# A change to a kernel

A Trainium2 kernel in raw Bass. Each change is traced through the code before it is run; then its result is given, and at the end why.

## The inputs

From the reference program:

~~~python
D_MODEL = 2048
BATCH = 1
SEQ = 512
DEPTH = 1
N_META = 16
CHUNK = 64
N_HEADS_A = 8
HEAD_DIM_K = 128
HEAD_DIM_V = 128
QK_DIM = N_HEADS_A * HEAD_DIM_K
V_DIM = N_HEADS_A * HEAD_DIM_V
CONV_K = 4
POOL_WINDOWS = (2, 4, 8, 16)
N_POOL_GROUPS = 4
POOL_GROUP_DIM = 256
POOL_DIM = N_POOL_GROUPS * POOL_GROUP_DIM
FFN_DIM = -(-(8 * D_MODEL) // (3 * 256)) * 256
RMS_EPS = 1e-6
L2_EPS = 1e-6
IN_SIZES = (QK_DIM, QK_DIM, V_DIM, V_DIM, N_HEADS_A, N_HEADS_A, POOL_DIM, D_MODEL, D_MODEL)
IN_DIM = QK_DIM * 2 + V_DIM * 2 + N_HEADS_A * 2 + POOL_DIM + D_MODEL * 2
kernel_name = 'hybrid_gated_deltanet_multiscale_pool_block'
_drawn_inputs = setup_inputs
def setup_inputs(seed: int = 0) -> dict:
    key = jax.random.key(seed)
    ks = jax.random.split(key, 20)
    f32 = jnp.float32
    nrm = lambda k, shape, scale: jax.random.normal(k, shape, f32) * scale
    gain = lambda k, shape: 1.0 + 0.02 * jax.random.normal(k, shape, f32)
    dt_init = jnp.exp(jax.random.uniform(ks[5], (DEPTH, N_HEADS_A), f32, np.log(1e-3), np.log(1e-1)))
    return {
        'x': nrm(ks[0], (BATCH, SEQ, D_MODEL), 1.0),
        'meta_tokens': nrm(ks[1], (N_META, D_MODEL), 1.0),
        'norm_mix_w': gain(ks[2], (DEPTH, D_MODEL)),
        'w_in': nrm(ks[3], (DEPTH, D_MODEL, IN_DIM), D_MODEL ** -0.5),
        'conv_w': nrm(ks[4], (DEPTH, CONV_K, 2 * QK_DIM + V_DIM), CONV_K ** -0.5),
        'a_log': jnp.log(jax.random.uniform(ks[6], (DEPTH, N_HEADS_A), f32, 1.0, 16.0)),
        'dt_bias': dt_init + jnp.log(-jnp.expm1(-dt_init)),
        'o_norm_w': gain(ks[7], (DEPTH, HEAD_DIM_V)),
        'w_proj_a': nrm(ks[8], (DEPTH, V_DIM, D_MODEL), V_DIM ** -0.5),
        'pool_w': nrm(ks[9], (DEPTH, N_POOL_GROUPS, POOL_GROUP_DIM, POOL_GROUP_DIM), POOL_GROUP_DIM ** -0.5),
        'pool_scale': gain(ks[10], (DEPTH, POOL_DIM)),
        'w_proj_b': nrm(ks[11], (DEPTH, POOL_DIM, D_MODEL), POOL_DIM ** -0.5),
        'w_out': nrm(ks[12], (DEPTH, D_MODEL, D_MODEL), D_MODEL ** -0.5),
        'norm_ffn_w': gain(ks[13], (DEPTH, D_MODEL)),
        'w_ffn_gate': nrm(ks[14], (DEPTH, D_MODEL, FFN_DIM), D_MODEL ** -0.5),
        'w_ffn_up': nrm(ks[15], (DEPTH, D_MODEL, FFN_DIM), D_MODEL ** -0.5),
        'w_ffn_down': nrm(ks[16], (DEPTH, FFN_DIM, D_MODEL), FFN_DIM ** -0.5),
        'norm_final_w': gain(ks[17], (D_MODEL,)),
    }
def setup_inputs(seed=0):
    import zlib
    import numpy as np
    out = dict(_drawn_inputs(seed))
    spreads = {}
    factors = {'norm_mix_w': 3.821,
     'o_norm_w': 27.66,
     'pool_scale': 22.708,
     'norm_ffn_w': 14.935,
     'norm_final_w': 7.997}
    for name, (base, spread) in spreads.items():
        noise = np.random.default_rng([zlib.crc32(name.encode()), seed]).standard_normal(out[name].shape)
        drawn = base * np.exp(spread * noise) if base else spread * noise
        out[name] = __import__('jax').numpy.asarray(drawn.astype(out[name].dtype))
    for name, factor in factors.items():
        out[name] = (out[name] * factor).astype(out[name].dtype)
    return out
~~~

## The kernel

This version passes the check below. Parts that the changes do not touch are left out, as marked.

~~~python
from contextlib import ExitStack
from dataclasses import dataclass
import numpy as np
import concourse.bass as bass
from concourse import mybir
from concourse.alu_op_type import AluOpType as ALU
F32 = mybir.dt.float32
F32R = mybir.dt.float32r
ACT = mybir.ActivationFunctionType
AX = mybir.AxisListType
P = 128
META = 16
# ... lines 13 to 15 left out
D = 2048
# ... lines 17 to 32 left out
UNIT = 256
BLOCK = 512
# ... lines 35 to 43 left out
TT = SEQ // P
CH = SEQ // P
GH = 4
# ... lines 47 to 61 left out
UNITS = 2 * PAIRS
STEADY = 4
A11, A12, S2, S1, S3, S4, A22 = range(7)
OUT_KAPPA, DN_KAPPA = (4, 4), (2, 4, 4, 4, 4, 4)
OUT_UNITS, DN_UNITS = 2 * len(OUT_KAPPA), 2 * len(DN_KAPPA)
ORDER = ("b11", "b21", "t2", "t1", "t3", "b22", "t4")
LAST_ORDER = ("b11", "b21", "t1", "t2", "b22", "t3", "t4")
H_11, H_12, H_22, H_21 = range(4)
READ = dict(b11=H_11, b21=H_11, t2=H_12, t1=H_22, t3=H_22, b22=H_12, t4=H_21)
# ... lines 71 to 73 left out
SQ_H, SQ_F = TT + 1, TT + 1 + 2 * TT
STORED0, GATE0, MG_STORED = FREE["gates_stored"] + 16 * N_GATES, 16 * N_MERGE, 32 * N_MERGE
@dataclass
class Rows:
# ... lines 78 to 87 left out
    def units(self):
        return 2 * len(self.kappa)
    def first_pair(self, b):
        return sum(self.kappa[:b])
    def order(self, m):
        return LAST_ORDER if m == self.units() - 1 else ORDER
    def count(self, m, what):
        return 7 * m + self.order(m).index(what) + 1
OUT = Rows(OUT_KAPPA, (2, 2), G_OUT, G_OUT, 0, 0, (0,) * 6, (16,) * (TT + 1) + (0, 0), 0, 0)
DN = Rows(DN_KAPPA, (6, 2), HL0 + 4 * UNITS, USED0 + 7 * UNITS, 4 * OUT_UNITS, 7 * OUT_UNITS,
          tuple(n + 16 * len(range(i, 4 * OUT_UNITS, 6)) for i, n in enumerate(OUT.raw_before)),
          tuple(n + 32 * len(OUT_KAPPA) for n in OUT.act_before), 16 * 4, 32 * N_MERGE)
SEMAPHORES = """
rows_landed ab_landed small_landed consts_built rows_turned vectors_ready vectors_more x_squared x_rms_a x_rms
x_diag x_turned x_weighted x_hi x_lo x_lo_v h_summed hi_ready lo_ready chunk_used a_done a_copied conv_step
conv_done qkv_ready ab_hi ab_lo ab_product ab_copied ab_done logits_copied ab_vec ab_act meta_staged meta_pe
meta_vec meta_act meta_pool staged qkv_turned gates_summed q_squared k_squared norms_a norms_summed
norms_ready q_eps_ready sums_copied g_differenced g_masked decay_exp decay_ready last_differenced decays_small
nbeg_ready beta_k_ready vb_ready kd_factor kd_ready kk_done kq_done nt_ready pt_ready s_products rhs_ready
qs_ready n_turned z_masked z_ready z_kept z_product mask_ready x_ready v_copied v_ready vx_product vn_product
vn_ready o_product ds_product o_ready state_ready o_squared o_sum o_mean o_rms o_scaled o_turned o_stored
# ... lines 109 to 115 stand in the diff
    ctx = ExitStack()
    with ctx:
        S = {n: ctx.enter_context(nc.semaphore(n)) for n in SEMAPHORES}
        landed = [ctx.enter_context(nc.semaphore(f"weights_landed{i}")) for i in range(SLOTS)]
# ... lines 120 to 123 left out
        h_dram = nc.dram_tensor("h_dram", [P, 4, 2, 2, BLOCK], F32).ap()
        mg_dram = nc.dram_tensor("mg_dram", [2, 7, N_MERGE, P, UNIT], F32).ap()
        act_dram = nc.dram_tensor("act_dram", [2, 7, PAIRS, P, UNIT], F32).ap()
        gates_dram = nc.dram_tensor("gates_dram", [2 * D, SEQ], F32).ap()
        top = [(nc.sbuf_base + 63) // 64 * 64]
        def place(name, shape, dtype=F32, at=None):
            size = int(np.prod(shape[1:])) * 4
            offset = top[0] if at is None else at
            if at is None:
                top[0] += (size + 63) // 64 * 64
            return nc.alloc_sbuf_tensor_at(name, shape, dtype, offset=offset)
        raw_base = top[0]
# ... lines 136 to 147 left out
        rms = place("rms", [P, 16])
# ... lines 149 to 167 left out
        hn_at = top[0]
# ... lines 169 to 246 left out
        s_at = hn_at + 64
# ... lines 248 to 264 left out
        t2s = [place(f"t2_{i}", [P, HEADS, P], at=a) for i, a in enumerate(two_at)]
        lo_2s = [place(f"lo_2_{i}", [P, HEADS, P], F32R, at=a) for i, a in enumerate(two_at)]
        hi_2s = [place(f"hi_2_{i}", [P, HEADS, P], F32R, at=a + 4096) for i, a in enumerate(two_at)]
# ... lines 268 to 278 left out
        act_hl = [place(f"act_hl{i}", [P, 2, 4, UNIT], F32R, at=hn_at + i * 8192) for i in range(7)]
        t3_buf = place("t3_buf", [P, 4, BLOCK], at=hn_at + 7 * 8192)
        hq = place("hq", [P, 4, 2, 2, BLOCK], at=hn_at + 4 * 16384)
        ring_at = [(whi_at, whi_at + 8192), (wlo_at, ext_at), (hn_at + 6 * 16384, hn_at + 6 * 16384 + 8192)]
        dn_hi = [place(f"dn_hi{i}", [P, 4, BLOCK], F32R, at=a[0]) for i, a in enumerate(ring_at)]
        dn_lo = [place(f"dn_lo{i}", [P, 4, BLOCK], F32R, at=a[1]) for i, a in enumerate(ring_at)]
# ... lines 285 to 291 stand in the diff
        PS = ctx.enter_context(nc.psum_tensor("psum", [P, 8, 512], F32))
        def bank(i, heads=GH):
            return PS[:, i, :].rearrange("p (h c) -> p h c", h=4)[:, 0:heads, :]
        def after(engine, name, count, before=0):
            if not (isinstance(count, int) and count <= 0):
                engine.wait_ge(S[name], before + count)
        def half_of(units, group):
            return HL0 + 4 * (units - 1) + group + 1
        BUFFERS = {"out": (out_raw, out_hi, out_lo, out_t1, out_t3, out_act, h),
                   "dn": (dn_raw, dn_hi, dn_lo, t1_buf, t3_buf, act_hl, hq)}
        def rows_buffers(st):
            return BUFFERS["out" if st is OUT else "dn"]
# ... lines 304 to 309 stand in the diff
            return slice(first, first + BLOCK)
        def rows_bank(st, m, what):
            if what in ("t1", "b22"):
                return 4
            return st.b_bank[min(m, 1)] if what == "b21" else (0, 6)[m % 2]
        def rows_source(st, m, what):
            raws, _, _, t1, t3, _, _ = rows_buffers(st)
            return {"b11": rows_block(st, m, 0)[0], "t2": rows_block(st, m, 1)[0], "b21": rows_block(st, m, 2)[0],
                    "b22": rows_block(st, m, 3)[0], "t1": t1, "t4": t1, "t3": t3}[what]
        HALVES = ((H_11, H_12), (H_21, H_22))
        def h_of(buf, t, q):
            return buf[:, HALVES[t // 2][q // 2], t % 2, q % 2, :]
        def zb_bank(i):
            return PS[:, 2 + i % 6, :]
        def turn_bank(u, q):
            return bank(q if TT < u < TT + 3 else 4 + q)
# ... lines 326 to 344 left out
        ssf = small[:, 112:112 + 4 * TT]
# ... lines 346 to 360 left out
        out_v = out[0].rearrange("(t p) d -> p t d", p=P)
# ... lines 362 to 374 left out
        def _(sp):
# ... lines 376 to 382 left out
            for name, count in FREE.items():
                sp.sem_inc(S[name], count)
            load_x(0, meta_tokens, META)
            load_x(1, x_v[:, 0, :], P)
            sp.dma_start(rows_a[:, :], conv_w[0].rearrange("j (m p) -> (j m) p", p=P)).then_inc(S["rows_landed"], 16)
            at = 0
            for v, n in ((norm_mix_w[0], KT), (norm_ffn_w[0], KT), (pool_scale[0], HEADS), (o_norm_w[0], 1)):
                sp.dma_start(rows_b[at:at + n, :], v.rearrange("(m p) -> m p", p=P)).then_inc(S["rows_landed"], 16)
# ... lines 391 to 438 left out
            def h_load(st, np_, places):
                for c in places:
                    t0, j = ((0, 0), (0, 1), (2, 1), (2, 0))[c]
                    dst = rows_buffers(st)[6][:, c, :, np_, :]
                    src = x_v[:, t0:t0 + 2, dn_cols(np_, j)] if st is OUT else h_dram[:, c, :, np_, :]
                    sp.dma_start(dst, src).then_inc(S[HQ_LANDED[np_]], 16)
            def rows_loads(st):
                for m in range(st.units()):
                    if st is OUT and m == 0:
                        sp.wait_ge(S["lo_ready"], st.group + st.count(m, "b11"))
                        rows_load(st, 1, 2)
                        sp.wait_ge(S["dn_t"], st.sums + 4)
                        sp.wait_ge(S["lo_ready"], st.group + st.count(m, "t2"))
# ... lines 452 to 456 left out
                        sp.wait_ge(S["lo_ready"], st.group + st.count(m, "b22"))
                        rows_load(st, 2, 1)
                        continue
                    if m + 1 < st.units():
                        sp.wait_ge(S["lo_ready"], st.group + st.count(m, "b11"))
                        rows_load(st, m + 1, 2)
                    reload = m % 2 == 1 and m + 1 < st.units()
                    def reload_act(q):
                        if reload:
                            b = (m + 1) // 2
                            sp.wait_ge(S["chunk_used"], st.used + 7 * m + q + 1)
# ... lines 468 to 471 left out
                    if m + 1 < st.units():
                        sp.wait_ge(S["dn_t"], st.sums + 4 * m + 4)
                        sp.wait_ge(S["lo_ready"], st.group + st.count(m, "t2"))
# ... lines 475 to 479 left out
                    if m + 2 < st.units():
                        sp.wait_ge(S["lo_ready"], st.group + st.count(m, "b22"))
# ... lines 482 to 485 left out
            sp.wait_ge(S["chunk_used"], G_MERGE)
# ... lines 487 to 501 left out
            sp.wait_ge(S["chunk_used"], G_OUT - 2)
            h_load(OUT, 0, (H_11, H_12, H_22, H_21))
            sp.wait_ge(S["chunk_used"], G_OUT)
# ... lines 505 to 511 left out
            def ffn_load(j, g):
                v = (fg_v, fu_v)[g]
                cols = slice(UNIT * j, UNIT * (j + 1)) if isinstance(j, int) else bass.ds(UNIT * j, UNIT)
                for half in range(2):
                    rows = slice(HEADS * half, HEADS * (half + 1))
                    sp.dma_start(fraw[g][:, rows, :], v[:, rows, cols]).then_inc(ffn_landed[g], 16)
            sp.wait_ge(S["dn_t"], 4 * OUT_UNITS)
            sp.wait_ge(S["lo_ready"], G_OUT + OUT.count(OUT_UNITS - 1, "b21"))
            sp.wait_ge(S["chunk_used"], G_OUT + OUT.count(OUT_UNITS - 1, "b11"))
            ffn_load(0, 0)
            for c, what, sem in ((H_11, "b21", "gates_stored"), (H_12, "b22", "gates_stored"), (H_22, "t3", "h_stored"),
                                 (H_21, "t4", "h_stored")):
                sp.wait_ge(S["dn_read"], OUT.count(OUT_UNITS - 1, what))
# ... lines 525 to 535 left out
            rows_load(DN, 0, 0)
            rows_load(DN, 0, 1)
            sp.wait_ge(S["lo_ready"], half_of(UNITS, 3))
            rows_load(DN, 0, 2)
            rows_load(DN, 0, 3)
            sp.wait_ge(S["comb_stored"], MG_STORED + 32 * DN_KAPPA[0])
            for q, what in enumerate(ORDER):
                sp.wait_ge(S["chunk_used"], USED0 + 7 * (UNITS - 1) + min(q // 2 + 1, 4))
                act_load(DN, 0, what)
            sp.wait_ge(S["chunk_used"], USED0 + 7 * UNITS - 2)
            h_load(DN, 0, (H_11, H_12))
            sp.wait_ge(S["chunk_used"], USED0 + 7 * UNITS - 1)
            h_load(DN, 0, (H_22, H_21))
            h_load(DN, 1, (H_11, H_12, H_22, H_21))
            sp.wait_ge(S["chunk_used"], USED0 + 7 * UNITS)
            rows_load(DN, 1, 0)
            rows_load(DN, 1, 1)
            rows_loads(DN)
            sp.wait_ge(S["comb_stored"], MG_STORED + 32 * PAIRS)
            sp.dma_start(scalew[:, :], norm_final_w.partition_broadcast(P)).then_inc(S["rows_landed"], 16)
# ... lines 556 to 563 stand in the diff
            built = [0]
            def const(ins):
                built[0] += 1
                ins.then_inc(S["consts_built"], 1)
                pool.wait_ge(S["consts_built"], built[0])
            const(pool.memset(ident[:], 0.0))
            const(pool.affine_select(out=ident[:], in_=ident[:], compare_op=ALU.not_equal, fill=1.0, base=0,
# ... lines 571 to 574 left out
            def rms_of(u, rows, total, ready, count):
                pool.wait_ge(S[ready], count)
                pool.tensor_scalar(rms_a[0:rows, u:u + 1], total, 1.0 / D, RMS_EPS, ALU.mult, ALU.add) \
                    .then_inc(S["x_rms_a"], 1)
                pool.wait_ge(S["x_rms_a"], u + 1)
                pool.tensor_tensor(rms[0:rows, u:u + 1], rms_a[0:rows, u:u + 1], minus_half[0:rows, 0:1], ALU.pow) \
                    .then_inc(S["x_rms"], 1)
            def lo_quads(u, ybuf, cols, n):
# ... lines 583 to 634 left out
            def stage(n, hf):
# ... lines 636 to 644 left out
                for b, t0 in ((7, QT), (8, K_T), (6, VT)):
                    pool.tensor_copy(B[b][:], qkv[:, t0 + h0:t0 + h0 + GH, tok]).then_inc(S["staged"], 1)
# ... lines 647 to 693 left out
            for i in range(HEADS):
# ... lines 695 to 697 left out
                for l in range(g + 1):
                    s = 1 << l
                    dst = win[l % 2]
# ... lines 701 to 707 left out
            with pool.Fori(0, N_MERGE) as u:
                for m in range(2):
                    pool.wait_ge(S["yb_gated"], FREE["yb_gated"] + 2 * u + m + 1)
                    after(pool, "comb_stored", 32 * u)
                    dst = mg[:, (M_A11, M_A12)[m]:(M_A21, M_A22)[m] + 1, :]
# ... lines 713 to 718 left out
            for t in range(TT):
                pool.wait_ge(S["f_mean"], t + 1)
                pool.tensor_tensor(rms[:, 9 + t:10 + t], rms_a[:, 9 + t:10 + t], minus_half[:, 0:1], ALU.pow) \
                    .then_inc(S["f_rms"], 1)
        @block.scalar
        def _(act):
            def split(g, g_static, whi=whi, wlo=wlo):
                s = slot(g_static)
                if isinstance(g, int):
                    act.wait_ge(landed[s], 16 * (g // SLOTS + 1))
                    if g >= SLOTS:
                        act.wait_ge(S["chunk_used"], g - (SLOTS - 1))
                else:
                    act.wait_ge(landed[s], 4 * (g - g_static % SLOTS) + 16)
                    act.wait_ge(S["chunk_used"], g - (SLOTS - 1))
                act.activation(whi[s][:], raw[s][:], ACT.Copy).then_inc(S["hi_ready"], 1)
            def square_tile(u):
                rows = META if u == 0 else P
                act.wait_ge(x_landed[u], 16)
                if u > 0:
                    act.wait_ge(S["x_squared"], u)
                act.activation(x_junk[0:rows, :], xt[u][0:rows, :], ACT.Square, accum_out=ssq[0:rows, u:u + 1]) \
                    .then_inc(S["x_squared"], 1)
            def hi_quads(u, ybuf, cols, n):
                for q in range(4):
                    act.wait_ge(S["x_weighted"], 4 * u + q + 1)
                    act.activation(hn_hi[:, 4 * q:4 * q + 4, cols], ybuf[q][:, :, 0:n], ACT.Copy).then_inc(S["x_hi"], 1)
# ... lines 746 to 870 left out
            def z_unit(u, beside):
                for c in range(4):
                    beside(c)
                    if c == 3:
# ... lines 875 to 878 left out
                        for m in range(2):
                            act.wait_ge(S["z_y"], FREE["z_y"] + 2 * u + m + 1)
                            act.activation(tile_of(o_hi, 2 * u + m), zy[:, m, :], ACT.Copy).then_inc(S["z_hi"], 1)
                    split(G_Z + 4 * u + c + 4, c, *((whi_m, wlo_m) if isinstance(u, int) else (whi, wlo)))
            def zb_tiles(c):
                for i in range(2 * c, 2 * c + 2):
                    act.wait_ge(S["zb_y"], i + 1)
                    act.activation(zb_hi[:, i, :], zb_y[i % 2], ACT.Copy).then_inc(S["zb_hi"], 1)
# ... lines 887 to 889 left out
            def rows_split(st, m, what):
                x, k = st.count(m, what) - 1, st.kappa[m // 2]
                if what in ("b11", "b21", "b22"):
                    _, sem, count = rows_block(st, m, ("b11", "", "b21", "b22").index(what))
                    act.wait_ge(sem, count)
                else:
                    act.wait_ge(S["dn_t"], st.sums + 4 * m + ("t1", "t3", "t2", "t4").index(what) + 1)
                if x >= 3:
                    act.wait_ge(S["chunk_used"], st.used + x - 2)
                elif st is OUT:
                    act.wait_ge(S["chunk_used"], (G_MERGE, G_OUT, G_OUT)[x])
                else:
                    act.wait_ge(S["chunk_used"], USED0 + 7 * (UNITS - 1) + (2, 5, 7)[x])
                act.activation(rows_buffers(st)[1][x % 3][:, 0:k, :], rows_source(st, m, what)[:, 0:k, :], ACT.Copy) \
                    .then_inc(S["hi_ready"], 1)
            def merge_act(u, splits=True):
                for c in range(4):
                    if c == 3:
# ... lines 908 to 915 left out
                        act.activation(mg_hi[:], mg[:, 0:7, :], ACT.Copy, scale=0.5).then_inc(S["merged_hi"], 1)
# ... lines 917 to 920 left out
                for hl, src in enumerate((mg_hi, mg_lo)):
                    dst = mg_dram[hl, :, u] if isinstance(u, int) else \
                        mg_dram[hl, :, bass.ds(u, 1)].rearrange("c o p t -> (c o) p t")
                    act.dma_start(dst.rearrange("c p t -> p c t"), src[:].bitcast(F32)).then_inc(S["comb_stored"], 16)
# ... lines 925 to 928 left out
            def square_h(t, part):
                before, count = ((7 * (OUT_UNITS - 1), 0) if part == 0 else
                                 (0, OUT.count(OUT_UNITS - 1, ("b22", "t4")[t // 2])))
                act.wait_ge(S["dn_read"], before + count)
                act.wait_ge(S["x_squared"], SQ_H + squared[0])
                first = 2 * (t // 2)
                act.activation(h_junk[:], h[:, first:first + 2, t % 2, part, :], ACT.Square,
                               accum_out=ssq[:, 5 + 2 * t + part:6 + 2 * t + part]).then_inc(S["x_squared"], 1)
# ... lines 937 to 946 left out
            def split_a(j, g):
                n = 2 * j + g
                act.wait_ge(ffn_landed[g], GATE0 + 32 * j + 32)
                if isinstance(n, int) and n == 0:
                    act.wait_ge(S["chunk_used"], USED0 - 1)
                else:
                    act.wait_ge(S["chunk_used"], USED0 + 7 * n - 5)
                act.activation(hi_a[:], fraw[g][:, :, 0:P], ACT.Copy).then_inc(S["hi_ready"], 1)
            def split_2(n):
                act.wait_ge(S["t_done"], 3 * (n + 1) - 1)
                after(act, "chunk_used", 7 * n - 4, USED0)
                act.activation(two(hi_2s, n)[:], two(t2s, n)[:], ACT.Copy).then_inc(S["hi_ready"], 1)
            def split_b(n):
                act.wait_ge(S["t_done"], 3 * (n + 1) - 2)
                if isinstance(n, int) and n == 0:
                    act.wait_ge(S["chunk_used"], USED0 - 1)
                else:
                    act.wait_ge(S["chunk_used"], USED0 + 7 * n - 2)
                act.activation(hi_b[:].rearrange("p (a k) n -> p a k n", a=2), t13[:], ACT.Copy).then_inc(S["hi_ready"], 1)
            def split_c(n, g):
                act.wait_ge(S["t_done"], 3 * (n + 1) - 0)
                if isinstance(n, int) and n == 0:
                    act.wait_ge(S["chunk_used"], USED0 - 1)
                else:
                    act.wait_ge(S["chunk_used"], USED0 + 7 * n)
                act.activation(hi_c[:], fraw[g][:, :, P:UNIT], ACT.Copy).then_inc(S["hi_ready"], 1)
            def evict_p1(n, g):
                act.wait_ge(S["chunk_used"], USED0 + 7 * n + 1)
                after(act, "c_done", 3 * n - 1)
                act.activation(e0[:], PS[:, 3 * g, 0:UNIT], ACT.Copy).then_inc(S["evicted"], 1)
            def evict_u2(n, g):
                act.wait_ge(S["chunk_used"], USED0 + 7 * n + 3)
                after(act, "c_done", 3 * n)
                act.activation(e1[:], PS[:, 3 * g, 0:UNIT], ACT.Copy).then_inc(S["evicted"], 1)
            def evict_q5(n, g):
                act.wait_ge(S["chunk_used"], USED0 + 7 * n + 4)
                act.wait_ge(S["c_done"], 3 * n + 1)
                act.activation(e0[:], PS[:, 3 * g + 2, 0:UNIT], ACT.Copy).then_inc(S["evicted"], 1)
# ... lines 985 to 996 left out
            def silu(j):
                act.wait_ge(S["c_done"], 3 * (2 * j + 1) - 0)
                act.activation(sg[:, 0:3, :], sg[:, 0:3, :], ACT.Silu).then_inc(S["silu"], 1)
                act.wait_ge(S["chunk_used"], USED0 + 14 * j + 7)
                after(act, "comb_sum", 4 * j)
                act.activation(sg[:, C_21, :], PS[:, 0, 0:UNIT], ACT.Silu).then_inc(S["silu"], 1)
            def comb_high(j):
                act.wait_ge(S["comb_sum"], 4 * j + 4)
                act.wait_ge(S["comb_stored"], MG_STORED + 32 * j)
                act.activation(comb_hi[:], comb[:], ACT.Copy).then_inc(S["comb_hi"], 1)
            def comb_store(j):
# ... lines 1008 to 1010 left out
                for hl, src in enumerate((comb_hi, comb_lo)):
                    dst = act_dram[hl, :, pair] if isinstance(j, int) else \
                        act_dram[hl, :, pair].rearrange("c o p t -> (c o) p t")
                    act.dma_start(dst.rearrange("c p t -> p c t"), src[:].bitcast(F32)).then_inc(S["comb_stored"], 16)
# ... lines 1015 to 1030 left out
            for n, (c, t, kh) in enumerate(A_PIECES[0:4]):
                act.wait_ge(S["x_weighted"], 4 * (TT + 1 + t) + 2 * kh + 2)
                act.activation(s_piece(s_hi, c, t), y_piece(t, kh), ACT.Copy).then_inc(S["x_hi"], 1)
            for t in range(2, TT):
                square_h(t, 1)
            def s_high(c, source, count):
                act.wait_ge(S["s_sum"], count)
                act.activation(s_hi[c][:], source, ACT.Copy).then_inc(S["x_hi"], 1)
            def first_unit_act():
# ... lines 1040 to 1043 left out
                for c, t, kh in A_PIECES[4:6]:
                    act.activation(s_piece(s_hi, c, t), y_piece(t, kh), ACT.Copy).then_inc(S["x_hi"], 1)
# ... lines 1046 to 1056 left out
            pair_act(PAIRS - 1, False, True)
            last = PAIRS - 1
            for q, what in enumerate(ORDER):
                rows_split(DN, 0, what)
                if q == 2:
# ... lines 1062 to 1081 stand in the diff
                s = slot(g_static)
                dve.wait_ge(S["hi_ready"], g + 1)
                dve.tensor_tensor(wlo[s][:], raw[s][:], whi[s][:].bitcast(F32), ALU.subtract).then_inc(S["lo_ready"], 1)
            def diagonal(u, rows=P):
                dve.wait_ge(S["x_rms"], u + 1)
                dve.tensor_scalar(diag[u][0:rows, 0:rows], ident[0:rows, 0:rows], rms[0:rows, u:u + 1], None,
                                  ALU.mult).then_inc(S["x_diag"], 1)
            def weight_quads(u, ybuf, w, cols, n):
                for q in range(4):
# ... lines 1091 to 1093 left out
                    dve.tensor_tensor(ybuf[q][:, :, 0:n], bank(4 + q)[:, :, 0:n],
                                      w[:, 4 * q:4 * q + 4].unsqueeze(2).broadcast_to([P, 4, n]), ALU.mult) \
                        .then_inc(S["x_weighted"], 1)
                for q in range(2, 4):
                    dve.wait_ge(S["x_hi"], 4 * u + q + 1)
                    dve.tensor_tensor(hn_lo[:, 4 * q:4 * q + 4, cols], ybuf[q][:, :, 0:n],
                                      hn_hi[:, 4 * q:4 * q + 4, cols].bitcast(F32), ALU.subtract) \
# ... lines 1101 to 1162 left out
            def meta_dve():
                count = [0]
                def meta(ins):
                    count[0] += 1
                    ins.then_inc(S["meta_vec"], 1)
                    dve.wait_ge(S["meta_vec"], count[0])
# ... lines 1169 to 1212 left out
            def gdn_dve(n, hf):
# ... lines 1214 to 1235 left out
                dve.tensor_tensor(B[6][:], bank(2), heads_of(bh), ALU.mult).then_inc(S["vb_ready"], 1)
# ... lines 1237 to 1243 left out
                dve.tensor_tensor(B[5][:], bank(1), heads_of(ged_k), ALU.mult).then_inc(S["kd_ready"], 1)
# ... lines 1245 to 1247 left out
                dve.tensor_tensor(B[10][:], bank(2), B[9][:], ALU.mult).then_inc(S["nt_ready"], 1)
                dve.wait_ge(S["kq_done"], v + 1)
                dve.tensor_tensor(B[4][:], bank(3), B[9][:], ALU.mult).then_inc(S["pt_ready"], 1)
# ... lines 1251 to 1261 left out
                dve.tensor_tensor(XB[0][:], bank(0), mask_buf[0][:], ALU.mult).then_inc(S["x_ready"], 1)
# ... lines 1263 to 1341 left out
            def rows_sum(st, m, what):
                k, (t1, t3) = st.kappa[m // 2], (b[:, 0:st.kappa[m // 2], :] for b in rows_buffers(st)[3:5])
                b11, b12, b21, b22 = (rows_block(st, m, i) for i in range(4))
# ... lines 1345 to 1375 left out
            def rows_read(st, m, q):
                what = st.order(m)[q]
                dst = rows_buffers(st)[6][:, READ[what], :, m % 2, :]
                first = rows_bank(st, m, what)
                dve.wait_ge(S["chunk_used"], st.used + 7 * m + q + 1)
                dve.wait_ge(S[HQ_LANDED[m % 2]], st.hq_before + 16 * 4)
                if 7 * m + q > 0:
                    dve.wait_ge(S["dn_read"], st.read + 7 * m + q)
                dve.tensor_tensor(dst, dst, PS[:, first:first + 2, :], ALU.subtract if what in ("t2", "t3") else ALU.add) \
                    .then_inc(S["dn_read"], 1)
# ... lines 1386 to 1449 left out
            def sum_of_h(t):
                dve.wait_ge(S["x_squared"], SQ_H + TT + t + 1)
                dve.tensor_reduce(rms_a[:, TT + 1 + t:TT + 2 + t], ssq[:, 5 + 2 * t:7 + 2 * t], AX.X, ALU.add) \
                    .then_inc(S["h_summed"], 1)
            def t_pair(j, g):
# ... lines 1455 to 1458 left out
                else:
                    dve.wait_ge(S["chunk_used"], USED0 + 7 * n - 2)
# ... lines 1461 to 1535 left out
            def c_11(j, g):
# ... lines 1537 to 1539 left out
                dve.wait_ge(S["chunk_used"], USED0 + 7 * n + 2)
                dve.wait_ge(S["evicted"], 3 * n + 1)
                dve.tensor_tensor((sg, comb)[g][:, C_11, :], e0[:], PS[:, 3 * g + 1, 0:UNIT], ALU.add).then_inc(S["c_done"], 1)
# ... lines 1543 to 1560 left out
            def up_products(j):
                dve.wait_ge(S["silu"], 2 * (j + 1) - 1)
                dve.wait_ge(S["c_done"], 6 * j + 6)
                dve.tensor_tensor(comb[:, 0:3, :], comb[:, 0:3, :], sg[:, 0:3, :], ALU.mult).then_inc(S["ay_done"], 1)
                dve.wait_ge(S["silu"], 2 * (j + 1) - 0)
                dve.wait_ge(S["chunk_used"], USED0 + 14 * j + 14)
                dve.tensor_tensor(sg[:, C_21, :], sg[:, C_21, :], PS[:, 3, 0:UNIT], ALU.mult).then_inc(S["ay_done"], 1)
                dve.wait_ge(S["ay_done"], 2 * (j + 1) - 1)
                dve.wait_ge(S["ay_done"], 2 * (j + 1) - 0)
# ... lines 1570 to 1578 left out
            def unit_dve(j, g, last=False, begun=False, begin=lambda: None, beside=lambda: None):
                n = 2 * j + g
                dst = (sg, comb)[g]
# ... lines 1582 to 1589 left out
                dve.wait_ge(S["chunk_used"], USED0 + 7 * n + 5)
                dve.wait_ge(S["evicted"], 3 * n + 3)
                dve.tensor_tensor(dst[:, C_22, :], e0[:], PS[:, 3 * g, 0:UNIT], ALU.subtract).then_inc(S["c_done"], 1)
# ... lines 1593 to 1595 left out
                dve.wait_ge(S["chunk_used"], USED0 + 7 * n + 6)
                dve.wait_ge(S["evicted"], 3 * n + 2)
                dve.tensor_tensor(dst[:, C_12, :], PS[:, 3 * g + 2, 0:UNIT], e1[:], ALU.subtract).then_inc(S["c_done"], 1)
# ... lines 1599 to 1605 left out
                    unit_dve(j, 0, begin=lambda: up_products(j - 1), beside=lambda: comb_low(j - 1))
                unit_dve(j, 1, last)
            pair_dve(0, True)
            for j in range(1, STEADY // 2):
                pair_dve(j)
# ... lines 1611 to 1638 stand in the diff
                pe.wait_ge(S["x_diag"], u + 1)
                for q in range(4):
                    if u not in (0, TT + 1):
                        pe.wait_ge(S["x_weighted"], 4 * u + q - 3)
                    for i in range(4):
# ... lines 1644 to 1652 left out
            def first_unit(g, halves, outs, done, last_tiles, beside=lambda c: None, between=lambda: None):
                for i in range(2):
# ... lines 1655 to 1657 left out
                    for c in range(4):
# ... lines 1659 to 1671 left out
                        if i == 1:
                            ins.then_inc(S["chunk_used"], 1)
                        else:
                            beside(c)
            def chunk_products(g, g_static, j, n_chunks, moving, outs, done, freed):
                s = slot(g_static)
                pe.wait_ge(S["lo_ready"], g + 1)
                for m in range(2):
                    if j == 0:
                        freed(m)
                    for k in range(4):
# ... lines 1683 to 1686 left out
                        for i, (lhs, mv) in enumerate(((w[0], hi), (w[0], lo), (w[1], hi))):
# ... lines 1688 to 1693 left out
                            if end and m == 1:
                                ins.then_inc(S["chunk_used"], 1)
# ... lines 1696 to 1700 left out
            pe.wait_ge(S["rows_landed"], 80)
# ... lines 1702 to 1779 left out
            def gdn_pe(n, hf):
# ... lines 1781 to 1796 left out
                pe.matmul(PS[:, 4, 8:16], upper[:, P - 1:P].broadcast_to([P, P]), gcur[hf], start=True, stop=True).then_inc(S["gates_summed"], 1)
# ... lines 1798 to 1912 left out
            def rows_products(st, beside=lambda m, q: None):
                _, his, los, _, _, acts, _ = rows_buffers(st)
                for m in range(st.units()):
                    k = st.kappa[m // 2]
# ... lines 1917 to 1925 stand in the diff
                            pe.wait_ge(S["dn_read"], st.read + st.count(m - back, last_of))
                        elif st is OUT:
                            if m == 1:
                                pe.wait_ge(S["yb_gated"], FREE["yb_gated"] + 2 * N_MERGE)
                            elif what == "t1":
                                pe.wait_ge(S["ya_gated"], FREE["ya_gated"] + 2 * N_MERGE)
                        elif m == 1:
                            if what == "b11":
                                pe.wait_ge(S["dn_read"], st.read + st.count(0, "b21"))
                            else:
                                pe.wait_ge(S["ay_done"], 2 * PAIRS)
                        elif what == "b11":
                            pe.wait_ge(S["silu"], 2 * PAIRS)
                        elif what == "t1":
                            pe.wait_ge(S["c_done"], 3 * UNITS)
                        for t in range(2):
                            out = PS[:, base + t, :]
                            for i in range(k):
                                a_hi, a_lo = (acts[c][:, hl, i, P * t:P * (t + 1)] for hl in range(2))
                                w_hi, w_lo = his[x % 3][:, i, :], los[x % 3][:, i, :]
# ... lines 1946 to 1952 stand in the diff
            def turn_h(tiles):
                for t in tiles:
                    turn_quads(TT + 1 + t, lambda k: h_of(h, t, k // 4)[:, P * (k % 4):P * (k % 4 + 1)], P)
            rows_products(OUT, lambda m, q: turn_h(range(2)) if m == OUT_UNITS - 1 and q == 5 else None)
            S_DONE = {A11: ("x_lo", 3), A12: ("x_lo", 4), S2: ("x_lo_v", 1), S1: ("x_lo_v", 2), S3: ("x_lo_v", 3),
                      S4: ("x_lo_v", 4), A22: ("x_lo_v", 5)}
            def product(c, w_hi, w_lo, k0, out, start, stop, first=False):
# ... lines 1960 to 1966 left out
                ins.then_inc(S["chunk_used"], 1)
            def unit_pe(j, g, first=False, beside=lambda: None):
# ... lines 1969 to 1977 left out
                pe.wait_ge(S["evicted"], 3 * (n + 1) - 2)
# ... lines 1979 to 1982 left out
                pe.wait_ge(S["evicted"], 3 * (n + 1) - 1)
                product(S3, hi_b, lo_b, HEADS, a, False, False, first)
                pe.wait_ge(S["lo_ready"], half_of(n + 1, 3))
                pe.wait_ge(S["evicted"], 3 * (n + 1) - 0)
                product(S4, hi_c, lo_c, HEADS, c, False, True, first)
                pe.wait_ge(S["c_done"], 3 * (n + 1) - 1)
# ... lines 1989 to 2013 left out
~~~

## The check

Each version is built for the chip and then run in the instruction-level simulator with its race detector on. The run must end, and the outputs must be finite and agree with the reference within bounds. A version can fail by a data race, a semaphore race, a deadlock, NaN or inf, wrong values, a read of memory that it has not written, or a refusal by the build. The simulator fills memory that was never written with NaN and refuses most reads of bytes that still belong to an earlier tile.

## Change 1, to the kernel above

~~~diff
--- before.py
+++ after.py
@@ -109,7 +109,7 @@
 gate_done gate_freed gates_stored p_done p_copied window_step pooled_ready z_done z_silu z_y z_hi z_lo zb_done
 zb_y zb_hi zb_lo ya_done yb_done ya_gated yb_gated merged_sum mg_sum merged_hi merged_lo xr_landed h_stored
 s_sum comb_sum comb_hi comb_lo comb_stored dn_t dn_read f_summed f_mean f_rms f_scaled out_stored t_done
-evicted c_done silu ay_done hq_landed
+evicted c_done silu ay_done hq_landed f_weighed f_copied dn_last
 """.split()
 def hybrid_block(nc, x, meta_tokens, norm_mix_w, w_in, conv_w, a_log, dt_bias, o_norm_w, w_proj_a, pool_w,
                  pool_scale, w_proj_b, w_out, norm_ffn_w, w_ffn_gate, w_ffn_up, w_ffn_down, norm_final_w, out):
@@ -285,7 +285,7 @@
         t1_buf = place("t1_buf", [P, 4, BLOCK], at=ext_at + 8192)
         dn_raw_at = (raw_base, raw_base + 8192, after_s, after_s + 8192, wlo_at + 8192, mixer_consts_at)
         dn_raw = [place(f"dn_raw{i}", [P, 4, BLOCK], at=a) for i, a in enumerate(dn_raw_at)]
-        ot = [place(f"ot{i}", [P, D], at=s_at + i * 8192) for i in range(TT)]
+        ot = [place(f"ot{i}", [P, 2, 2, 2, BLOCK], at=a) for i, a in enumerate((hn_at, raw_base))]
         scalew = place("scalew", [P, D], at=after_s + 16384)
         f_junk = place("f_junk", [P, BLOCK], at=after_s + 16384 + 8192)
         assert top[0] <= nc.sbuf_usable_end, (top[0], nc.sbuf_usable_end)
@@ -304,6 +304,7 @@
         def rows_block(st, m, i):
             x = 4 * m + i
             return rows_buffers(st)[0][x % 6], dn_landed[x % 6], st.raw_before[x % 6] + 16 * (x // 6 + 1)
+        LAST_BANK = 0
         HQ_LANDED = ("xr_landed", "hq_landed")
         def dn_cols(np_, j):
             first = BLOCK * np_ + 2 * BLOCK * j
@@ -556,8 +557,9 @@
             for t in range(TT):
                 for i in range(2):
                     cols = slice(D // 2 * i, D // 2 * (i + 1))
+                    sp.wait_ge(S["f_copied"], t + 1)
                     sp.wait_ge(S["f_scaled"], 2 * t + i + 1)
-                    sp.dma_start(out_v[:, t, cols], ot[t][:, cols]).then_inc(S["out_stored"], 16)
+                    sp.dma_start(out_v[:, t, cols], ot[t // 2][:, t % 2, i].rearrange("p a n -> p (a n)")).then_inc(S["out_stored"], 16)
             sp.wait_ge(S["out_stored"], 16 * 2 * TT)
         @block.gpsimd
         def _(pool):
@@ -1062,20 +1064,34 @@
                     comb_high(last)
                 if q == 3:
                     comb_store(last)
+            squares = iter(range(4 * TT))
+            def square_f(t, place_, a, read):
+                n, col = next(squares), 4 * t + 2 * a + place_ % 2
+                act.wait_ge(S["dn_read"], DN.read + 7 * (DN_UNITS - 2 + a) + read)
+                if n > 0:
+                    act.wait_ge(S["x_squared"], SQ_F + n)
+                act.activation(f_junk[:], hq[:, place_, t % 2, a, :], ACT.Square,
+                               accum_out=ssf[:, col:col + 1]).then_inc(S["x_squared"], 1)
+            def scale_f(t):
+                act.wait_ge(S["f_weighed"], 2 * (1 - t // 2) + 2)
+                act.wait_ge(S["f_rms"], t + 1)
+                act.activation(ot[t // 2][:, t % 2, :, 0, :], ot[t // 2][:, t % 2, :, 0, :], ACT.Copy, scale=rms[:, 9 + t:10 + t]) \
+                    .then_inc(S["f_copied"], 1)
             for m in range(1, DN_UNITS):
                 for what in DN.order(m):
+                    if m == DN_UNITS - 1 and what in ("t3", "t4"):
+                        for place_ in ((H_11, H_12) if what == "t3" else (H_21, H_22)):
+                            for t in ((0, 1) if what == "t3" else (2, 3)):
+                                square_f(t, place_, 0, 7)
                     rows_split(DN, m, what)
-            n = 0
-            for m in (DN_UNITS - 2, DN_UNITS - 1):
-                for t0, place_, read in ((0, H_11, 2), (0, H_12, 5), (2, H_22, 6), (2, H_21, 7)):
-                    act.wait_ge(S["dn_read"], DN.read + 7 * m + (7 if m == DN_UNITS - 2 else read))
-                    for i in range(2):
-                        if n > 0:
-                            act.wait_ge(S["x_squared"], SQ_F + n)
-                        col = 4 * (t0 + i) + 2 * (m % 2) + place_ % 2
-                        act.activation(f_junk[:], hq[:, place_, i, m % 2, :], ACT.Square,
-                                       accum_out=ssf[:, col:col + 1]).then_inc(S["x_squared"], 1)
-                        n += 1
+            for t, place_, read in ((0, H_11, 2), (1, H_11, 2), (0, H_12, 5), (1, H_12, 5)):
+                square_f(t, place_, 1, read)
+            scale_f(0)
+            scale_f(1)
+            for t, place_, read in ((2, H_22, 6), (3, H_22, 6), (2, H_21, 7), (3, H_21, 8)):
+                square_f(t, place_, 1, read)
+            scale_f(2)
+            scale_f(3)
         @block.vector
         def _(dve):
             def split(g, g_static, whi=whi, wlo=wlo):
@@ -1611,28 +1627,56 @@
             with dve.Fori(STEADY // 2, PAIRS - 1) as j:
                 pair_dve(j)
             pair_dve(PAIRS - 1, False, True)
+            def weigh_f(place_):
+                t, i = (0, place_) if place_ in (H_11, H_12) else (2, H_21 - place_)
+                dve.wait_ge(S["rows_landed"], 96)
+                dve.wait_ge(S["dn_read"], DN.read + 7 * (DN_UNITS - 1))
+                dve.tensor_tensor(ot[t // 2][:, :, i, 0, :], hq[:, place_, :, 0, :],
+                                  scalew[:, 2 * BLOCK * i:2 * BLOCK * i + BLOCK].unsqueeze(1).broadcast_to([P, 2, BLOCK]),
+                                  ALU.mult).then_inc(S["f_weighed"], 1)
             def beside_down(m, q):
                 if m == 0 and q == 3:
                     comb_low(PAIRS - 1)
+                if m == DN_UNITS - 1 and q >= 5:
+                    weigh_f((H_21, H_22)[q - 5])
             rows_begin(DN)
             up_products(PAIRS - 1)
             rows_dve(DN, beside_down)
-            for q in range(4, 7):
-                rows_read(DN, DN_UNITS - 1, q)
-            dve.wait_ge(S["rows_landed"], 96)
-            for t in range(TT):
+            def mean_f(t):
                 dve.wait_ge(S["x_squared"], SQ_F + 8 + 4 * (t // 2) + (3 + t % 2))
                 dve.tensor_reduce(rms_s[:, t:t + 1], ssf[:, 4 * t:4 * t + 4], AX.X, ALU.add).then_inc(S["f_summed"], 1)
                 dve.wait_ge(S["f_summed"], t + 1)
                 dve.tensor_scalar(rms_a[:, 9 + t:10 + t], rms_s[:, t:t + 1], 1.0 / D, RMS_EPS, ALU.mult, ALU.add) \
                     .then_inc(S["f_mean"], 1)
+            def scale_f(t):
                 dve.wait_ge(S["f_rms"], t + 1)
                 for i in range(2):
-                    place_ = HALVES[t // 2][i]
-                    cols = slice(D // 2 * i, D // 2 * (i + 1))
-                    dve.scalar_tensor_tensor(ot[t][:, cols].rearrange("p (a n) -> p a n", a=2), hq[:, place_, t % 2, :, :],
-                                             rms[:, 9 + t:10 + t], scalew[:, cols].rearrange("p (a n) -> p a n", a=2),
-                                             ALU.mult, ALU.mult).then_inc(S["f_scaled"], 1)
+                    cols = slice(2 * BLOCK * i + BLOCK, 2 * BLOCK * (i + 1))
+                    dve.scalar_tensor_tensor(ot[t // 2][:, t % 2, i, 1, :], hq[:, HALVES[t // 2][i], t % 2, 1, :], rms[:, 9 + t:10 + t],
+                                             scalew[:, cols], ALU.mult, ALU.mult).then_inc(S["f_scaled"], 1)
+            def last_read(bank, t, used, read):
+                dst = hq[:, H_21, t, 1, :]
+                dve.wait_ge(S["chunk_used"], DN.used + 7 * (DN_UNITS - 1) + used)
+                dve.wait_ge(S["dn_read"], DN.read + 7 * (DN_UNITS - 1) + read)
+                return dve.tensor_tensor(dst, dst, PS[:, bank + t, :], ALU.add)
+            rows_read(DN, DN_UNITS - 1, 4)
+            weigh_f(H_11)
+            weigh_f(H_12)
+            mean_f(0)
+            mean_f(1)
+            scale_f(0)
+            scale_f(1)
+            rows_read(DN, DN_UNITS - 1, 5)
+            chain = rows_bank(DN, DN_UNITS - 1, "t3")
+            last_read(chain, 0, 6, 6).then_inc(S["dn_last"], 1)
+            last_read(chain, 1, 6, 6).then_inc(S["dn_last"], 1)
+            for t in range(2):
+                dve.wait_ge(S["dn_last"], 1 + t)
+                last_read(LAST_BANK, t, 7 + t, 6 + t).then_inc(S["dn_read"], 1)
+            mean_f(2)
+            mean_f(3)
+            scale_f(2)
+            scale_f(3)
         @block.tensor
         def _(pe):
             def turn_quads(u, src, rows):
@@ -1917,9 +1961,14 @@
                     for q, what in enumerate(st.order(m)):
                         x, c, base = 7 * m + q, COMBO[what], rows_bank(st, m, what)
                         start = BANK_FREE[what] is None
+                        at_end = st is DN and m == st.units() - 1
+                        if at_end and what == "t4":
+                            start, base = True, LAST_BANK
                         pe.wait_ge(S["lo_ready"], st.group + x + 1)
                         pe.wait_ge(act_landed[c], st.act_before[c] + 32 * (m // 2 + 1))
-                        if not start:
+                        if at_end and what == "t4":
+                            pe.wait_ge(S["dn_read"], st.read + st.count(m - 1, "t4"))
+                        elif not start:
                             pe.wait_ge(S["dn_read"], st.read + st.count(m, BANK_FREE[what]))
                         elif m >= 2 or m == 1 and what == "t1" or m == 1 and what == "b21" and st is OUT:
                             back, last_of = {"b11": (2, "t4"), "b21": (1, "b21"), "t1": (1, "b22")}[what]
@@ -1946,7 +1995,9 @@
                                 pe.matmul(out, a_hi, w_hi, start=start and i == 0, stop=False, skip_group_check=True)
                                 pe.matmul(out, a_hi, w_lo, start=False, stop=False, skip_group_check=True)
                                 ins = pe.matmul(out, a_lo, w_hi, start=False, skip_group_check=True,
-                                                stop=i == k - 1 and what in ("b21", "b22", "t4"))
+                                                stop=i == k - 1 and (what in ("b21", "b22", "t4") or at_end and what == "t3"))
+                            if at_end and what == "t4" and t == 0:
+                                ins.then_inc(S["chunk_used"], 1)
                         ins.then_inc(S["chunk_used"], 1)
                         beside(m, q)
             BANK_FREE = {"b11": None, "t2": "b11", "t3": "t2", "t4": "t3", "b21": None, "t1": None, "b22": "t1"}
~~~

### Trace

1. The hunks, in order.
 - Semaphores: `f_weighed`, `f_copied`, `dn_last` added.
 - `ot`: four [P, D] tiles at `s_at` become two 16384-byte tiles, at `hn_at` and `raw_base`.
 - `LAST_BANK = 0` added.
 - SP store: extra wait on `f_copied`, new source view of `ot`.
 - Scalar: squares reordered by `square_f`, eight of them moved before the last t3/t4 splits; `scale_f` scales `ot` block a=0 in place.
 - Vector: `weigh_f`, `mean_f`, `scale_f`, `last_read`; the last t4 read is split by tile.
 - Tensor: the last t4 starts fresh in banks 0 and 1, with an extra `chunk_used` increment; the last t3 gets `stop`.

2. Memory of `ot[0]`: hn_at to hn_at+16384. `act_hl[i]` sits at hn_at + 8192i, so it covers `act_hl[0]` and `act_hl[1]`, which are A11 and A12. `hq` starts at hn_at+65536 and `t3_buf` at +57344, both clear. Can PE still read A11 or A12? The first writer is `weigh_f(H_11)`, after `rows_read(DN, 11, 4)`, which waits for `chunk_used` at used+77+5. Products q=0..4 of unit 11 (b11, b21, t1, t2, b22) are then complete. `COMBO` is left out; the enumeration A11, A12, S2, S1, S3, S4, A22 lines up with `ORDER`, and the algebra pairs b11 with A11 and b21 with A12, so t3 and t4 use indices 4 and 6. The region is free.

3. Memory of `ot[1]`: raw_base to +16384, exactly `dn_raw[0]` and `dn_raw[1]`. Unit 11 uses x=44..47, and mod 6 that is 2, 3, 4, 5. Slots 0 and 1 last held x=42 and 43, b21 and b22 of unit 10. `weigh_f` runs at q=5 and 6 of unit 11 after `dn_read >= DN.read + 77`. Read 77 follows the last product of unit 10, which needed its hi and lo splits and its sums. All readers of slots 0 and 1 are past, and no load x>=48 exists.

4. Does `weigh_f` block the vector queue? It needs `rows_landed` 96. SP issues `scalew` after `rows_loads(DN)`, whose last waits belong to m=10, and after `comb_stored`; none depends on unit 11. `dn_read` 77 comes from the same queue. The code left for after the loop, reads q=4..6, implies a lag of three, so read (10, t4) comes near q=2 of unit 11, before q=5. No cycle.

5. Does `square_f(..., 0, 7)` on Scalar before the t3 split deadlock? It waits for 7*10+7 = 77. That read needs products of unit 10 and only early splits of unit 11, already issued. It passes. `f_junk` is now written earlier, at after_s+24576 for 2048 bytes. `dn_raw[2]` and `[3]` end at after_s+16384 and `scalew` at +24576. `ext_at` and `mixer_consts_at` are left out, so this separation is not fully shown, and no printed line contradicts it.

6. Tensor on t4 of unit 11. `rows_bank` gives 6 for the chain b11, t2, t3; b21 takes banks 2, 3, and t1 and b22 take 4, 5. Banks 0, 1 last held the chain of unit 10, whose last read is count 77. The new wait is `st.read + st.count(10, "t4")`, which is 77. `start=True` clears each bank's bits on i=0, as the Trainium skill (PSUM) states for `first_mm` per bank and quadrant. Each tile has its own bank.

7. Is the value of H_21 kept? Before, one read added b11+t2+t3+t4 accumulated in bank 6. Now `last_read(6, t)` adds b11+t2+t3 and `last_read(0, t)` adds the t4 product, both with add. The sum is the same.

8. Counts of `last_read`. After q=5 `dn_read` is 83. Chain reads wait for `chunk_used` +6 and `dn_read` +6, so t3 is complete; PE meanwhile writes only banks 0 and 1. Then t=0 waits for `dn_last` 1, `chunk_used` +7 (increment after t==0) and `dn_read` +6; t=1 waits for `dn_last` 2, +8 and `dn_read` +7, which t=0 supplied. Bank 0 is read while PE writes bank 1; the skill says different banks run clean. The same-engine read-after-write on `hq` has its wait through `dn_last`.

9. Squares. n=0..3 are H_11, H_12 for tiles 0, 1; n=4..7 are H_21, H_22 for tiles 2, 3; n=8..11 are (0,H_11), (1,H_11), (0,H_12), (1,H_12). `mean_f(0)` waits for 8+3=11, which includes (0,H_12); `mean_f(1)` for 12. Then n=12..15 are (2,H_22), (3,H_22), (2,H_21), (3,H_21); the waits are 15 and 16. Columns 4t+2a+place%2 cover each group of four. Reads required: H_11 2, H_12 5 (b22 is fifth in `LAST_ORDER`), H_22 6, H_21 7 for tile 2 and 8 for tile 3. All match the increments.

10. Cycle across Scalar, Vector and Pool? Vector: read 4, weigh H_11 and H_12 (`f_weighed` 4), mean 0 needs squares 11, which need only `dn_read` 77+5. Pool raises `f_rms`, and Scalar `scale_f(0)` needs `f_weighed` 4 and `f_rms` 1. Vector `scale_f(0)`, `(1)`, then reads 83..85 and means 2, 3 behind Scalar's last squares. Scalar `scale_f(2)` needs `f_weighed` 2. It drains.

11. Output layout. `weigh_f`: H_11 i=0, H_12 i=1, H_21 i=0, H_22 i=1, matching `HALVES`. Weight columns are 1024i to +512 for a=0, and 1024i+512 to 1024(i+1) for a=1. The store flattens (a n) to 1024 columns, as `dn_cols` lays them. Scalar's `scale_f` touches only a=0, Vector's `scale_f` only a=1. SP waits for `f_copied` t+1 and `f_scaled` 2t+i+1, covering both writers.

12. Vector `scale_f` reads `hq` at a=1 written by the same engine: `mean_f` waited on squares that waited on those reads, so this is closed. An in-place Copy ACTIVATE with a [P,1] scale is within what the skill's ScalarE page gives for scale operands.

13. Weighing: no fault follows from the printed lines. The riskiest new access is `weigh_f(H_11)` writing over A11 and A12 while PE runs t3 and t4; the `chunk_used` wait at +5 in `rows_read(DN, 11, 4)` closes it given the operand pairing. The leftover doubt is the unseen layout around `f_junk`. The forecast is a pass.

Verdict before the run: it passes the check (chance of passing: 85 in 100).

### Result

The version passed the check. It also gave the right result on a Trainium2 chip.

## Why change 1 passed

A near version failed with a data race:

~~~text
RaceCondition: Single-core race (core 0)
WRITE(ot_249) without proper synchronization with prior op READ(act_hl2_229) which is PE instruction #16677, but this WRITE is only synchronized with PE instructions through #16675.
Prior Instruction I-12229 :  PE Matmult out=[dt.float32@psum_set+3072:[[4096, 128], [1, 512]]] in=[dt.float32r@dn_lo2_241_set:[[2048, 128], [1, 512]], dt.float32r@act_hl2_229_set:[[2048, 128], [1, 128]]] start_tensor_calc=False stop_tensor_calc=False tile_size=(128, 128) tile_position=(0, 0) 
[cut]
~~~

From that version to this one (the hunks that bear on the fault; 3 others are left out):

~~~diff
--- before.py
+++ after.py
@@ -286,5 +286,5 @@
         dn_raw_at = (raw_base, raw_base + 8192, after_s, after_s + 8192, wlo_at + 8192, mixer_consts_at)
         dn_raw = [place(f"dn_raw{i}", [P, 4, BLOCK], at=a) for i, a in enumerate(dn_raw_at)]
-        ot = place("ot", [P, TT, 2, 2, BLOCK], at=s_at)
+        ot = [place(f"ot{i}", [P, 2, 2, 2, BLOCK], at=a) for i, a in enumerate((hn_at, raw_base))]
         scalew = place("scalew", [P, D], at=after_s + 16384)
         f_junk = place("f_junk", [P, BLOCK], at=after_s + 16384 + 8192)
@@ -1089,5 +1089,5 @@
             scale_f(0)
             scale_f(1)
-            for t, place_, read in ((2, H_22, 6), (3, H_22, 6), (2, H_21, 8), (3, H_21, 9)):
+            for t, place_, read in ((2, H_22, 6), (3, H_22, 6), (2, H_21, 7), (3, H_21, 8)):
                 square_f(t, place_, 1, read)
             scale_f(2)
@@ -1632,5 +1632,5 @@
                 dve.wait_ge(S["rows_landed"], 96)
                 dve.wait_ge(S["dn_read"], DN.read + 7 * (DN_UNITS - 1))
-                dve.tensor_tensor(ot[:, t:t + 2, i, 0, :], hq[:, place_, :, 0, :],
+                dve.tensor_tensor(ot[t // 2][:, :, i, 0, :], hq[:, place_, :, 0, :],
                                   scalew[:, 2 * BLOCK * i:2 * BLOCK * i + BLOCK].unsqueeze(1).broadcast_to([P, 2, BLOCK]),
                                   ALU.mult).then_inc(S["f_weighed"], 1)
@@ -1673,5 +1673,5 @@
             for t in range(2):
                 dve.wait_ge(S["dn_last"], 1 + t)
-                last_read(LAST_BANK, t, 7 + t, 6 + t + (t > 0)).then_inc(S["dn_read"], 1)
+                last_read(LAST_BANK, t, 7 + t, 6 + t).then_inc(S["dn_read"], 1)
             mean_f(2)
             mean_f(3)
~~~

The easiest place to break is the early weighing in `beside_down`. At q 5 of unit 11 it calls `weigh_f(H_21)`, before `rows_read(DN, DN_UNITS - 1, 4)`. It waits for `rows_landed` and for `DN.read + 7 * (DN_UNITS - 1)`, which is 77 reads. That covers unit 10, not unit 11's products.

The near version put one 32768-byte `ot` at `s_at = hn_at + 64`. Its tile 2 began at hn_at+16448, inside `act_hl2` (hn_at+16384 to +24576). The message names the write of `ot` against PE's read of `act_hl2` with `dn_lo2`, output at element 3072, which is bank 6. In unit 11 that is likely t2: x = 80, and 80 % 3 = 2. The message itself says PE was synchronized only through #16675, while the read is #16677.

Now `at=a` over `(hn_at, raw_base)` sends tiles 2 and 3 to `raw_base`, over `dn_raw[0]` and `dn_raw[1]`. These last held x = 42 and 43, blocks of unit 10, so the 77 reads are enough. Tiles 0 and 1 lie over `act_hl0` and `act_hl1`, and are written only after read 4, which waits for `chunk_used` +5. b11 and b21 are then finished. The deciding rule is the checker's: a write must be ordered after earlier reads of the same bytes.

The trace in hindsight. The forecast was right. Step 3 decided it, with step 2 for the other tile: 77 reads free x = 42 and 43, and `chunk_used` +5 frees A11 and A12. Step 13 calls `weigh_f(H_11)` the riskiest new access, a ranking that no run tests; the near run, with its other layout, failed inside `act_hl2`, likely at a tile 2 address written by the earlier `weigh_f(H_21)`, which has no `chunk_used` wait of its own. Step 2's pairing rested on the left-out `COMBO`, step 4 on an inferred read lag, and step 5 on left-out addresses; the pass reports no conflict there. The recount in steps 8 and 9 holds. The near version also waited for `dn_read` +8 with only +7 supplied, so Vector would likely hang later (not run); the passing version waits for +7.

To carry over. When an output tile is laid over operand buffers and written early, compute its byte range per sub-tile and check that the first write of each sub-tile waits for the last matmul or split that reads those bytes.
